# A change to a kernel

A Trainium2 kernel in raw Bass. Each change is traced through the code before it is run; then its result is given, and at the end why.

## The inputs

From the reference program:

~~~python
D_MODEL = 1024
BATCH = 1
SEQ = 512
DEPTH = 2
GRID_W = 64
CTX_LEN = 256
HEAD_DIM = 64
A_HEADS = D_MODEL // 128
A_KV_HEADS = A_HEADS // 4
A_GROUP = A_HEADS // A_KV_HEADS
B_HEADS = D_MODEL // 256
B_VDIM = 2 * HEAD_DIM
A_WIDTH = A_HEADS * HEAD_DIM
B_WIDTH = B_HEADS * B_VDIM
D_MIX = A_WIDTH + B_WIDTH
A_Q = A_HEADS * HEAD_DIM
A_KV = A_KV_HEADS * HEAD_DIM
B_QK = B_HEADS * 2 * HEAD_DIM
B_V = B_HEADS * B_VDIM
COL_SIZES = (A_Q, A_KV, A_KV, B_QK, B_QK, B_V)
D_IN = sum(COL_SIZES)
D_FF = ((8 * D_MODEL // 3 + 127) // 128) * 128
CONV_W = 3
Q_BLOCK = 128
ROPE_THETA = 10000.0
EPS = 1e-6
kernel_name = "hybrid_gqa_diffattn_convffn_dit"
_drawn_inputs = setup_inputs
def setup_inputs(seed: int = 0) -> dict:
    key = jax.random.key(seed)
    ks = jax.random.split(key, 24)
    f32 = jnp.float32
    nrm = lambda k, shape, s: jax.random.normal(k, shape, f32) * s
    return {
        "x": nrm(ks[0], (BATCH, SEQ, D_MODEL), 1.0),
        "c": nrm(ks[1], (BATCH, D_MODEL), 1.0),
        "ctx": nrm(ks[2], (BATCH, CTX_LEN, D_MODEL), 1.0),
        "c_ctx": nrm(ks[3], (D_MODEL,), 1.0),
        "w_ada": nrm(ks[4], (DEPTH, D_MODEL, 6 * D_MODEL), 0.3 * D_MODEL ** -0.5),
        "b_ada": nrm(ks[5], (DEPTH, 6 * D_MODEL), 0.02),
        "g_attn": 1.0 + nrm(ks[6], (DEPTH, D_MODEL), 0.02),
        "w_in": nrm(ks[7], (DEPTH, D_MODEL, D_IN), D_MODEL ** -0.5),
        "g_qa": 1.0 + nrm(ks[8], (DEPTH, HEAD_DIM), 0.02),
        "g_ka": 1.0 + nrm(ks[9], (DEPTH, HEAD_DIM), 0.02),
        "lam_q1": nrm(ks[10], (DEPTH, HEAD_DIM), 0.1),
        "lam_k1": nrm(ks[11], (DEPTH, HEAD_DIM), 0.1),
        "lam_q2": nrm(ks[12], (DEPTH, HEAD_DIM), 0.1),
        "lam_k2": nrm(ks[13], (DEPTH, HEAD_DIM), 0.1),
        "g_sub": 1.0 + nrm(ks[14], (DEPTH, B_VDIM), 0.02),
        "w_o": nrm(ks[15], (DEPTH, D_MIX, D_MODEL), D_MIX ** -0.5),
        "g_ffn": 1.0 + nrm(ks[16], (DEPTH, D_MODEL), 0.02),
        "w_up": nrm(ks[17], (DEPTH, D_MODEL, 2 * D_FF), D_MODEL ** -0.5),
        "conv_w": nrm(ks[18], (DEPTH, CONV_W, 2 * D_FF), CONV_W ** -0.5),
        "conv_b": nrm(ks[19], (DEPTH, 2 * D_FF), 0.02),
        "w_down": nrm(ks[20], (DEPTH, D_FF, D_MODEL), D_FF ** -0.5),
        "g_final": 1.0 + nrm(ks[21], (D_MODEL,), 0.02),
    }
def setup_inputs(seed=0):
    import zlib
    import numpy as np
    out = dict(_drawn_inputs(seed))
    spreads = {}
    factors = {'g_attn': 8.0,
     'g_qa': 8.0,
     'g_ka': 8.0,
     'lam_q1': 8.0,
     'lam_k1': 8.0,
     'lam_q2': 4.483,
     'lam_k2': 3.747,
     'g_sub': 8.0,
     'g_ffn': 8.0,
     'conv_b': 8.0,
     'g_final': 2.742}
    for name, (base, spread) in spreads.items():
        noise = np.random.default_rng([zlib.crc32(name.encode()), seed]).standard_normal(out[name].shape)
        drawn = base * np.exp(spread * noise) if base else spread * noise
        out[name] = __import__('jax').numpy.asarray(drawn.astype(out[name].dtype))
    for name, factor in factors.items():
        out[name] = (out[name] * factor).astype(out[name].dtype)
    return out
~~~

## The kernel

This version passes the check below. Parts that the changes do not touch are left out, as marked.

~~~python
import math
from contextlib import ExitStack
import concourse.bass as bass
from concourse import mybir
D = 1024
DEPTH = 2
SEQ, CTX = 512, 256
TOK = SEQ + CTX
GRID_W = 64
P = 128
HD = 64
KT = D // P
A_HEADS, A_KV, B_HEADS = D // 128, D // 512, D // 256
FF_TILES = ((8 * D // 3 + 127) // 128)
EPS = 1e-6
# ... lines 16 to 21 left out
B_TILE = 6
HEADS = B_TILE - 1
QUAD, BLOCK = 32, 256
N_BLOCKS = TOK // BLOCK
HEAD_ROWS = QUAD * N_BLOCKS
LAYER_UNITS = IN_TILES + KT + 2 * FF_TILES + len(PARTS) * KT
N_UNITS = DEPTH * LAYER_UNITS
RAW, RING = 2, 4
# ... lines 30 to 33 left out
FIRST_GROUP = 4
# ... lines 35 to 42 left out
ADA_PER_PAIR = [1, 2, 2]
ADA_IN_DOWN = [KT, KT, KT // 2]
ADA_MIXED = MID_END + PARTS[0] + KT
# ... lines 46 to 52 stand in the diff
S_IDENT, S_ONES = 0, 128
S_BADA = 256
S_GATTN = S_BADA + DEPTH * N_ADA
S_GFFN = S_GATTN + DEPTH * KT
S_GFIN = S_GFFN + DEPTH * KT
S_CONV = S_GFIN + KT
S_GSUB = S_CONV + DEPTH * 2 * FF_TILES * 4
S_GQ = S_GSUB + DEPTH
S_GK = S_GQ + DEPTH
# ... lines 62 to 68 stand in the diff
    return [(0, SEQ), (SEQ, TOK)] if l < DEPTH - 1 else [(0, SEQ)]
def unit0(l):
    return l * LAYER_UNITS
def in_unit(l, u):
    return unit0(l) + u
def wo_unit(l):
    return unit0(l) + IN_TILES
def half_unit(l, d, second):
# ... lines 77 to 82 stand in the diff
    return up_unit(l, part) + 2 * PARTS[part]
def bank_of(c):
    return 2 * ((c % LAYER_UNITS - IN_TILES) % 4)
# ... lines 86 to 105 left out
def mixing_plan(l, counts):
    ops = []
    def op(eng, kind, us, pos, need, **kw):
        x = dict(kw, eng=eng, kind=kind, us=us, pos=pos, need=[n for n in need if n is not None], l=l)
        ops.append(x)
        return x
    groups = token_groups(l)
    a_order = [(g, j, half) for j in range(A_HEADS // 2) for g in range(len(groups)) for half in range(2 - g)]
    items = []
    for g, j, half in a_order:
        t0 = groups[g][0] + half * 256
        items.append(dict(kind="A", g=g, j=j, t0=t0, t1=t0 + 256, lanes=4))
    n_a = len(items)
    for b in range(B_HEADS):
        for g, (t0, t1) in enumerate(groups):
            items.append(dict(kind="B", g=g, j=b, t0=t0, t1=t1, lanes=(t1 - t0) // P))
    for n, it in enumerate(items):
# ... lines 123 to 126 left out
    at_b = [next(it["n"] for it in items if it["kind"] == "B" and it["j"] == b) for b in range(B_HEADS)]
# ... lines 128 to 142 left out
    plan = dict(l=l, items=items, units=units)
    for y in units:
# ... lines 145 to 147 left out
        else:
            w = windows[(u - B_TILE) // 3]
            at = spread(*w, 4)[(u - B_TILE) % 3:][:1] * 3
            step = (w[1] - w[0]) / 3
# ... lines 152 to 155 left out
    def project(y):
        u = y["u"]
        y["slices"] = []
        for g, (t0, t1) in enumerate(y["groups"]):
# ... lines 160 to 163 left out
            else:
# ... lines 165 to 167 left out
                for k, at in zip(ks, pos):
                    need = list(before.values()) + [y.get("WL")]
# ... lines 170 to 191 left out
        before = rope_free.get(u < 12)
# ... lines 193 to 321 left out
    def attention(it):
        nonlocal n_pair, slot, prev_pair, n_t, prev_item
        n = it["n"]
        B = it["kind"] == "B"
# ... lines 326 to 338 left out
        for qi, qt in enumerate(it["qt"]):
            at = n - 1 + (qi + .2) / nq
            need = [k["LO"], q["LO"]]
# ... lines 342 to 348 left out
            for m in range(2):
# ... lines 350 to 352 left out
                need = [mx]
# ... lines 354 to 390 left out
        nt = len(it["kt"])
        cols = it["lanes"] * P
        it["cols"] = cols
        for j, kt in enumerate(it["kt"]):
            tid = n_t
            n_t += 1
            need = list(it["PS"]) if j == 0 else [it["T"][-1]]
# ... lines 398 to 408 left out
            need = [lo, it["V"][-1] if it["V"] else None, v["VL"][-1]]
# ... lines 410 to 416 left out
        need = [it["V"][-1]]
# ... lines 418 to 444 left out
    for it in items:
# ... lines 446 to 448 left out
    at = at_b[3] - .9
    o_split = {}
    for k in (2, 3, 0, 1):
        need = [it["done"] for it in a_items] + [a_items[-1]["S"][-1]]
        if k < 2:
            need.append(units[-1]["AD"])
# ... lines 455 to 460 stand in the diff
        n = len(jobs)
        start = [jobs[-1]["EA"]] if jobs else list(bank[7].values())
        for i, (dt, need, what) in enumerate(chunks):
            last = op("PE", kind, dt, 1000 + n + .01 * i, start + need + ([last] if last else []), job=n, what=what,
# ... lines 465 to 470 left out
    unit_job = {}
    for d in part_tiles(l):
# ... lines 473 to 477 left out
        unit_job[u] = x["part"]
        if d % 2:
            c = wo_unit(l) + RING + u
            wh = op("ACT", "WH", 1.06, 700 + d, [x["last"]], c=c, P=x["last"])
            wl = op("POOL", "WL", 2.45, 700 + d, [wh], c=c, WH=wh)
# ... lines 483 to 489 stand in the diff
    now = dict.fromkeys(engines, 0.)
    order = {e: [] for e in engines}
# ... lines 492 to 527 left out
def backbone(nc, x_in, cc_in, small_in, lam_in, tab_in, first_in, ada_in, w_in, out, x_spill, c_spill):
# ... lines 529 to 535 left out
    KB = 1024
    R_X = base
    R_H = R_X + 32 * KB
    R_QKV = R_H + 48 * KB
    R_O = R_QKV + 54 * KB
# ... lines 541 to 543 left out
    at = [R_SMALL]
    def place(name, shape, dt, offset):
        return nc.alloc_sbuf_tensor_at(name, shape, dt, offset=offset)
    def small(name, shape, dt=f32):
        n = 4
        for s in shape[1:]:
            n *= s
        a = place(name, shape, dt, at[0])
        at[0] += -(-n // 32) * 32
        return a
# ... lines 554 to 561 left out
    qa_lo = [place(f"qa_lo{j}", [P, TOK], f32r, R_QKV + (15 + 6 * j) * KB) for j in range(4)]
    a_raw = [place(f"a_raw{u}", [P, TOK], f32, R_QKV + (36 + 3 * u) * KB) for u in range(B_TILE)]
    a_sq = [place(f"a_sq{i}", [P, TOK], f32, R_X + (12 + 3 * i) * KB) for i in range(2)]
    head_r = place("head_r", [HEAD_ROWS, BLOCK], f32, R_X + 18 * KB)
# ... lines 566 to 571 stand in the diff
    qb_hi = [place(f"qb_hi{b}", [P, TOK], f32r, R_QKV + (b_home[b] + 6) * KB) for b in range(B_HEADS)]
    qb_lo = [place(f"qb_lo{b}", [P, TOK], f32r, R_QKV + (b_home[b] + 9) * KB) for b in range(B_HEADS)]
    vb_hi = [place(f"vb_hi{b}", [P, TOK // P, P], f32r, R_QKV + (b_home[b] + 12) * KB) for b in range(B_HEADS)]
    vb_lo = [place(f"vb_lo{b}", [P, TOK // P, P], f32r, R_QKV + (b_home[b] + 15) * KB) for b in range(B_HEADS)]
# ... lines 576 to 578 left out
    straight = [place(f"straight{i}", [P, SEQ], f32, rope_at[i]) for i in range(2)]
    swapped = [place(f"swapped{i}", [P, SEQ], f32, rope_at[i] + 2 * KB) for i in range(2)]
    c_bc = place("c_bc", [P, 2, D], f32, R_X + 24 * KB)
    sqsum = place("sqsum", [P, TOK], f32, R_QKV + 48 * KB)
# ... lines 583 to 589 stand in the diff
    a_lo = place("a_lo", [P, 8, TOK], f32r, R_QKV + 24 * KB)
    o_sb = place("o_sb", [P, KT, TOK], f32, R_O)
    conv_g = place("conv_g", [P, TOK], f32, R_O)
# ... lines 593 to 616 left out
    sm = small("sm", [P, S_END])
# ... lines 618 to 629 left out
    nb = small("nb", [P, 8])
    rs = small("rs", [P, 8])
    ri = small("ri", [P, 8])
    rl = small("rl", [P, 8])
# ... lines 634 to 641 stand in the diff
    def c_held(s):
        return ps[:, 4 + 2 * s:6 + 2 * s, :].rearrange("p a b -> p (a b)")
# ... lines 644 to 653 left out
    ident = sm[:, S_IDENT:S_IDENT + P]
    ones = sm[:, S_ONES:S_ONES + P]
    ctx = ExitStack()
    with ctx:
        ps = ctx.enter_context(nc.psum_tensor("ps", [P, 8, 512], f32))
        def sem(name):
            return ctx.enter_context(nc.semaphore(name))
# ... lines 661 to 693 left out
        head_sd_done = sem("head_sd_done")
        head_r_done = sem("head_r_done")
# ... lines 696 to 701 stand in the diff
        qk_lo_done = sem("qk_lo_done")
        v_turned = sem("v_turned")
# ... lines 704 to 725 left out
        o_copied = sem("o_copied")
        o_added = sem("o_added")
        osq_done = sem("osq_done")
        o_normed = sem("o_normed")
# ... lines 730 to 732 left out
        sqsum_done = sem("sqsum_done")
        ss_done = sem("ss_done")
# ... lines 735 to 740 stand in the diff
        h_hi_done = sem("h_hi_done")
        h_lo_done = sem("h_lo_done")
# ... lines 743 to 774 left out
        def wait_unit(e, c, i=0):
# ... lines 776 to 778 left out
            elif r < IN_TILES + RING:
                e.wait_ge(part_done, parts_before(l) + plans[l]["unit_job"][r - IN_TILES])
            elif r < IN_TILES + KT:
                wait_tile(e, wo_unit(l) + 2 * (r - IN_TILES - RING) + 1)
# ... lines 783 to 795 left out
        def wait_output(e, it):
            if it["kind"] == "A":
                e.wait_ge(o_added, it["OA"]["no"])
            else:
                e.wait_ge(o_copied, it["OC"]["no"])
# ... lines 801 to 804 left out
        def n_tiles(groups):
            return sum((b - a) // P for a, b in groups)
# ... lines 807 to 821 left out
        def part_out(j, c, i):
            _, t0, t1 = parts_of(j)[i]
            at = 512 - (t1 - t0) if i == 0 and len(norms[j]) == 1 else 0
            return ps[:, bank_of(c) + i, at:at + t1 - t0]
        def tile_out(l, c, g):
            t0, t1 = token_groups(l)[g]
            if l == DEPTH - 1 and c - up_unit(l, 0) < RING - 1:
                return ps[:, bank_of(c):bank_of(c) + 2, :].rearrange("p a b -> p (a b)")[:, 512 - SEQ // 2:512 + SEQ // 2]
# ... lines 830 to 840 stand in the diff
        def stat_base(s):
# ... lines 842 to 847 stand in the diff
            def load_unit(c, i=0, first=False):
                if not first:
# ... lines 850 to 874 left out
            sp.dma_start(sm[:, :], small_in).then_inc(small_loaded, 16)
            sp.dma_start(lamv[:, :, :, :].rearrange("p l a k -> p (l a k)"), lam_in).then_inc(small_loaded, 16)
            n_first = FIRST_ADA // FIRST_GROUP
            def load_first(g):
                dst = ada_first[:, g * FIRST_GROUP:(g + 1) * FIRST_GROUP, :].rearrange("p a k -> p (a k)")
                for h in range(2):
                    half = slice(h * FIRST_GROUP * D // 2, (h + 1) * FIRST_GROUP * D // 2)
                    sp.dma_start(dst[:, half], first_in[g, :, half]).then_inc(first_ada_loaded[2 * g + h], 16)
# ... lines 883 to 949 left out
        def _(pool):
# ... lines 951 to 1005 left out
        def _(pe):
            def spread_stats(s, cols, pieces):
                for k, (bank, col) in enumerate(pieces):
                    r = n_r[:, cols + k:cols + k + 1].broadcast_to([P, P])
                    pe.wait_ge(scales_done, stat_index(s) + 1)
                    nc.tensor.matmul(ps[:, bank, col:col + P], r, ident, start=True, stop=True).then_inc(spread_done, 1)
# ... lines 1012 to 1018 left out
                spread_stats(("norm", 0, 0), 0, [(6 + t // 4, (t % 4) * P) for t in range(n_tiles(norms[0]))])
            def part_stats(j, i):
                _, t0, t1 = parts_of(j)[i]
# ... lines 1022 to 1027 left out
            def part_spread(j, i):
                _, t0, t1 = parts_of(j)[i]
# ... lines 1030 to 1085 left out
            def mixing(plan):
# ... lines 1087 to 1113 left out
                def head_squares(x):
# ... lines 1115 to 1119 left out
                    sel = sm[:, S_SEL + n * QUAD:S_SEL + (n + 1) * QUAD]
# ... lines 1121 to 1125 left out
                def head_factors(x):
# ... lines 1127 to 1136 left out
                    for b in range(y["width"] // BLOCK):
                        g, at = divmod(b * BLOCK, SEQ)
                        pair = 2 * (N_BLOCKS * y["place"] + b)
                        rows = hot[:, pair:pair + 2, :].rearrange("p m a -> p (m a)")
# ... lines 1141 to 1173 left out
                def turn(x):
# ... lines 1175 to 1179 left out
                    else:
                        pe.wait_ge(head_normed, last_no(plan["FM"]))
# ... lines 1182 to 1185 left out
                def values(x):
                    it, tid, j, kt = x["it"], x["tid"], x["j"], x["kt"]
                    first, last = j == 0, j == len(it["kt"]) - 1
                    if first:
                        if it["prev"]:
                            wait_output(pe, it["prev"])
                        else:
                            pe.wait_ge(head_normed, last_no(plan["FM"]))
                        pe.wait_ge(v_lo_done, it["v"]["VL"][-1]["no"])
                    pe.wait_ge(pt_lo_done, x["LOT"]["no"])
# ... lines 1196 to 1212 left out
                def output_early(x):
# ... lines 1214 to 1219 left out
                    for k in x["what"]:
                        pe.wait_ge(oa_lo_done, plan["o_split"][k]["no"])
# ... lines 1222 to 1227 left out
                for x in plan["order"]["PE"]:
# ... lines 1229 to 1240 left out
                    elif x["kind"] == "T":
                        turn(x)
# ... lines 1243 to 1267 stand in the diff
                pe.wait_ge(w_lo_done, c + 1)
                for k in ks:
                    if second:
                        pe.wait_ge(o_lo_done, sub_oh[l] + (k + 1) * len(groups))
                    else:
                        pe.wait_ge(oa_lo_done, plans[l]["o_split"][k]["no"])
                    for g, (t0, t1) in enumerate(groups):
                        mm = three(ps[:, bank_of(wo_unit(l) + d) + g, 0:t1 - t0], half_weights(l, d, k, second),
                                   half_output(k, second, t0, t1), k == 0 and (not second or d >= FIRST_OUT[l]),
                                   k == PART_A - 1 and second)
                if ks[-1] == PART_A - 1:
                    mm.then_inc(unit_done if second else part_done, 1)
# ... lines 1280 to 1298 left out
            def first_units(c, n, norm):
                for j in range(n):
                    pe.wait_ge(w_lo_done, c + j + 1)
                    pe.wait_ge(tail_read, TAIL * (norm - 1) + j + 1)
                for i, (g, t0, t1) in enumerate(parts_of(norm)):
# ... lines 1304 to 1306 left out
                    for k in range(KT):
                        pe.wait_ge(h_lo_done, h_no(norm, k, i) + 1)
# ... lines 1309 to 1371 left out
            for l in range(DEPTH):
                groups = token_groups(l)
                if l == 0:
                    first_modulation()
                first_tiles(l)
# ... lines 1377 to 1383 stand in the diff
                    turns, c = n // 2, up_unit(l, part)
                    if part == 0:
# ... lines 1386 to 1403 left out
        def _(act):
            A = nc.scalar.activation
            step = Steps(act, act_step)
            def unit_hi(c, i=0):
                if c >= RING:
                    wait_unit(act, c - RING, i)
                act.wait_ge(w_loaded[c % RAW], 32 * i + 16 * (c // RAW + 1))
                A(w_hi[:, c % RING, :], w_raw[:, c % RAW, :], ACT.Copy).then_inc(w_hi_done, 1)
# ... lines 1412 to 1418 stand in the diff
                A(n_sd[:, dst:dst + cols], ps[:, bank, src:src + cols], ACT.Sqrt, bias=eps[:, :], scale=1.0 / width) \
                    .then_inc(sd_done, 1)
            def part_sd(j, i):
                _, t0, t1 = parts_of(j)[i]
# ... lines 1423 to 1430 left out
            def piece_hi(q):
# ... lines 1432 to 1436 left out
                A(first_hi[q % HI_RING][:, :], w[:, p * PIECE:(p + 1) * PIECE], ACT.Copy).then_inc(first_hi_done, 1)
            def copy_row(g):
                act.wait_ge(first_used, 1 + g * PIECES)
                width = FIRST_GROUP * P
                A(mod_row[:, g * width:(g + 1) * width], ps[0:4, g, 0:width], ACT.Copy).then_inc(mod_row_copied, 1)
# ... lines 1442 to 1454 left out
                stats_sd(("norm", 0, 0), (5, 0, 0), n_tiles(norms[0]), D)
# ... lines 1456 to 1467 left out
            def conditioning(k):
# ... lines 1469 to 1476 left out
                if k == 5:
                    A(c_held(0), c_bc[:, 0, :], ACT.Copy).then_inc(c_held_done, 1)
                if k == KT - 1:
                    A(c_held(1), c_bc[:, 1, :], ACT.Copy).then_inc(c_held_done, 1)
            def tail_hi(c, j):
# ... lines 1482 to 1489 left out
                for n in range(TAIL):
                    act.wait_ge(tail_read, TAIL * (j - 1) + n + 1)
# ... lines 1492 to 1509 left out
            def sqrt_table():
                A(act_scrap[:, :], sm[:, 0:1], ACT.Sqrt)
# ... lines 1512 to 1515 left out
            def square_part(j, i, n):
                _, t0, t1 = parts_of(j)[i]
                d = KT - TAIL + n
                square_x(d, j, t0, t1, squares_base(j) + d + i * TAIL)
            def mixing(plan):
# ... lines 1521 to 1580 left out
                def exponentials(x):
# ... lines 1582 to 1590 left out
                    else:
                        dst = p_sb[:, it["slots"][x["lane"]], 0:k]
                        before = it["freed"][x["lane"]]
                        if before:
                            act.wait_ge(turned, before["T"][-1]["no"])
                        elif it["n"] == 1:
                            act.wait_ge(head_spread, last_no(plan["SP"]))
# ... lines 1598 to 1602 left out
                def turned_hi(x):
                    it, tid = x["it"], x["tid"]
                    n = it["cols"]
                    act.wait_ge(turned, x["T"]["no"])
# ... lines 1607 to 1610 left out
                    A(pt_hi[tid % TURNS][:, 0:n], ps[:, 4 + tid % TURNS, 0:n], ACT.Copy).then_inc(pt_hi_done, 1)
                def output(x):
                    it, n = x["it"], x["it"]["cols"]
                    act.wait_ge(pv_done, x["V"]["no"])
                    if it["kind"] == "A":
                        r = slice(HD * (it["j"] % 2), HD * (it["j"] % 2) + HD)
                        dst = o_sb[r, it["j"] // 2:it["j"] // 2 + 3:2, it["t0"]:it["t1"]]
                        A(dst, ps[0:HD, 6, 0:n].rearrange("p (m t) -> p m t", m=2), ACT.Copy).then_inc(o_copied, 1)
                    else:
# ... lines 1620 to 1623 left out
                        A(o_sb[:, 4 + it["j"], it["t0"]:it["t1"]], ps[:, 6, 0:n], ACT.Copy).then_inc(o_copied, 1)
                def early_hi(x):
                    k = x["k"]
                    act.wait_ge(o_added, plan["last_a"]["OA"]["no"])
                    for m in range(2):
                        act.wait_ge(scores_done[m], plan["last_a"]["S"][-1]["no"])
                    if k < 2:
                        act.wait_ge(roped_done, units[-1]["AD"]["no"])
                    T = groups[-1][1]
                    A(oh[:, k, 0:T], o_sb[:, k, 0:T], ACT.Copy).then_inc(oa_hi_done, 1)
                def part_out_copy(x):
# ... lines 1635 to 1640 left out
                    A(part_o[:, d - FIRST_OUT[l], t0:t1], ps[:, 7, 0:t1 - t0], ACT.Identity, bias=zero[:, :],
                      scale=mod[:, x["g"], gate:gate + 1]).then_inc(part_copied, 1)
                for x in plan["order"]["ACT"]:
                    kind = x["kind"]
                    if kind == "WH":
                        unit_hi(x["c"])
                    elif kind == "OH":
# ... lines 1648 to 1653 stand in the diff
                        A(head_r[:, :], ps[0:HEAD_ROWS, squares_bank, 0:BLOCK], ACT.Sqrt, bias=eps[0:HEAD_ROWS, :], scale=1.0 / HD) \
                            .then_inc(head_sd_done, 1)
                    elif kind == "RH":
                        act.wait_ge(head_r_done, plan["SR"]["no"])
                        A(head_hi[:, :], head_r[:, :], ACT.Copy).then_inc(head_hi_done, 1)
# ... lines 1659 to 1677 left out
            A(silu_wide[:, :, 0:2], silu_cols[:, :, :], ACT.Copy).then_inc(silu_hi_done, 1)
# ... lines 1679 to 1681 left out
            for l in range(DEPTH):
                groups = token_groups(l)
                T = groups[-1][1]
# ... lines 1685 to 1689 left out
                else:
                    act.wait_ge(x_spilled, 16)
                    act.dma_start(x_sb[:, :, 0:SEQ], x_spill).then_inc(x_loaded, 16)
# ... lines 1693 to 1707 stand in the diff
                    act.wait_ge(o_normed, sub_sq[l] + k - 3)
                    output_hi(k)
                if FIRST_OUT[l] > 2:
                    unit_hi(wo_unit(l) + 2 * RING - 1)
                for d in range(KT - TAIL):
                    act.wait_ge(bank_read, evac_index(wo_unit(l) + d) + 1)
                    square_x(d, 2 * l + 1, 0, T, squares_base(2 * l + 1) + d)
                    if d % 2:
                        unit_hi(up_unit(l, 0) + d // 2)
                tail_hi(wo_unit(l) + KT - TAIL, 2 * l + 1)
                for part, n in enumerate(PARTS):
                    pair0 = l * FF_TILES + sum(PARTS[:part])
                    A(act_scrap[:, :], sm[:, 0:1], ACT.Silu)
                    def pairs(i, s=0, part=part, pair0=pair0, groups=groups, T=T, l=l):
                        for half in range(2 * s, 2 * s + 2):
                            for gv, buf in enumerate((conv_g, conv_v)):
# ... lines 1724 to 1726 left out
                                act.wait_ge(a_lo_done, 2 * i + (pair0 + half + 1))
                                for g, (t0, t1) in enumerate(groups):
                                    ins = A(buf[:, t0:t1], tile_out(l, c, g), ACT.Identity,
                                            bias=sm[:, bass.ds(8 * i + (wcol + 3), 1)],
                                            scale=sm[:, bass.ds(8 * i + (wcol + 1), 1)])
                                ins.then_inc(conv_started, 1)
                                unit_hi(c + RING, i)
                            act.wait_ge(bank_read, 4 * i + (evac_index(up_unit(l, part) + 2 * half) + 1))
                            A(conv_g[:, 0:T], conv_g[:, 0:T], ACT.Silu).then_inc(silu_done, 1)
                            act.wait_ge(prod_done, 2 * i + (pair0 + half + 1))
                            A(a_hi[:, 2 * i + half, 0:T], conv_g[:, 0:T], ACT.Copy).then_inc(a_hi_done, 1)
# ... lines 1738 to 1760 left out
        def _(dve):
            V = nc.vector
            step = Steps(dve, dve_step)
# ... lines 1764 to 1802 left out
            def ada_late(part):
                c = MID_ADA + sum(MID_LATE[:part])
                for n in range(c, c + MID_LATE[part]):
                    for s in range(2):
                        ada_stream(n, s)
# ... lines 1808 to 1841 left out
            def stats_scales(s, at, cols):
                dve.wait_ge(sd_done, stat_index(s) + 1)
                V.reciprocal(n_r[:, at:at + cols], n_sd[:, at:at + cols]).then_inc(scales_done, 1)
# ... lines 1845 to 1851 left out
            def add_part(j, i, n):
                _, t0, t1 = parts_of(j)[i]
                d = KT - TAIL + n
                add_squares(d, t0, t1, squares_base(j) + d + i * TAIL)
            def part_scales(j, i):
                _, t0, t1 = parts_of(j)[i]
# ... lines 1858 to 1861 left out
            def part_scaled(j, i, k):
                g, t0, t1 = parts_of(j)[i]
                if j == len(norms) - 1:
                    scale, dst, done = sm[:, S_GFIN + k:S_GFIN + k + 1], y_sb[:, k, t0:t1], y_done
                else:
                    gs = gs1 if j % 2 == 0 else gs2
                    scale, dst, done = gs[:, g, k:k + 1], ht[:, k % 2, t0:t1], ht_done
# ... lines 1869 to 1965 left out
            def mixing(plan):
# ... lines 1967 to 2019 left out
                def reciprocal(x):
                    sid = x["sid"]
                    dve.wait_ge(exp_done, x["EX"]["no"])
                    if x["before"]:
                        dve.wait_ge(scaled_done, x["before"]["no"])
                    V.reciprocal(ri[:, sid % 8:sid % 8 + 1], rs[:, sid % 8:sid % 8 + 1]).then_inc(recip_done, 1)
# ... lines 2026 to 2041 left out
                def output_add(x):
                    it, n = x["it"], x["it"]["cols"]
                    dve.wait_ge(o_copied, it["OC"]["no"])
# ... lines 2045 to 2048 left out
                def early_lo(x):
                    k = x["k"]
                    T = token_groups(l)[-1][1]
# ... lines 2052 to 2055 left out
                for x in plan["order"]["DVE"]:
# ... lines 2057 to 2064 left out
                    elif kind == "SR":
                        dve.wait_ge(head_sd_done, plan["SD"]["no"])
                        V.reciprocal(head_r[:, :], head_r[:, :]).then_inc(head_r_done, 1)
                    elif kind == "RL":
                        dve.wait_ge(head_hi_done, plan["RH"]["no"])
                        V.scalar_tensor_tensor(head_both[:, :], head_hi[:, :].bitcast(f32), sm[0:HEAD_ROWS, S_HALF:S_HALF + 1],
                                               head_r[:, :], ALU.mult, ALU.add).then_inc(head_both_done, 1)
# ... lines 2072 to 2089 left out
                    else:
                        output_add(x)
            step.mark(V.memset(eps[:, :], EPS))
# ... lines 2093 to 2098 stand in the diff
                                                lamv[:, l, 2 * n, :], lamv[:, l, 2 * n + 1, :], 1.0, 0.0,
                                                ALU.mult, ALU.add, lamw[:, 2 * l + n:2 * l + n + 1]))
            V.tensor_scalar(gsub[:, 0:1], sm[:, S_GSUB:S_GSUB + 1], 1.0 - LAM_INIT[0], None, ALU.mult) \
# ... lines 2102 to 2113 left out
            for l in range(DEPTH):
                groups = token_groups(l)
                T = groups[-1][1]
                nt = n_tiles(groups)
                one = sm[0:HEAD_ROWS, S_HOT:S_HALF].rearrange("p (n o) -> p n o", o=1)
# ... lines 2119 to 2150 stand in the diff
                        xs = x_sb[:, x_col, t0:t1]
                        ins = V.scalar_tensor_tensor(xs, ps[:, bank_of(c) + g, 0:t1 - t0],
                                                     mod[:, g, l * N_ADA + gate + x_col:l * N_ADA + gate + x_col + 1],
                                                     xs, ALU.mult, ALU.add)
# ... lines 2155 to 2166 left out
                for d in range(KT - TAIL):
                    if d >= FIRST_OUT[l]:
                        dve.wait_ge(part_added, sum(KT - n for n in FIRST_OUT[:l]) + d - FIRST_OUT[l] + 1)
# ... lines 2170 to 2178 left out
                dve.wait_ge(part_added, sum(KT - n for n in FIRST_OUT[:l + 1]))
                add_squares(KT - TAIL - 1, 0, T, squares_base(2 * l + 1) + KT - TAIL - 1)
                tail(wo_unit(l) + KT - TAIL, 2 * KT, 2 * l + 1)
                for part, n in enumerate(PARTS):
# ... lines 2183 to 2185 left out
                    def pairs(i, s=0, part=part, pair0=pair0, l=l, groups=groups, T=T, ada0=ada0,
                              per_pair=per_pair):
                        for half in range(2 * s, 2 * s + 2):
                            for gv, buf in enumerate((conv_g, conv_v)):
                                c = up_unit(l, part) + 2 * half + gv
                                wcol = S_CONV + (l * 2 * FF_TILES + gv * FF_TILES + sum(PARTS[:part]) + half) * 4
                                dve.wait_ge(conv_started, 4 * i + (2 * (pair0 + half) + gv + 1))
                                for tap in range(2):
# ... lines 2194 to 2203 left out
                                    if tap == 0:
                                        step.wait()
                                ins.then_inc(bank_read, 1)
                            dve.wait_ge(silu_done, 2 * i + (pair0 + half + 1))
# ... lines 2208 to 2210 left out
                            dve.wait_ge(a_hi_done, 2 * i + (pair0 + half + 1))
                            V.tensor_tensor(a_lo[:, 2 * i + half, 0:T], conv_g[:, 0:T],
                                            a_hi[:, 2 * i + half, 0:T].bitcast(f32), ALU.subtract).then_inc(a_lo_done, 1)
# ... lines 2214 to 2253 left out
def kernel(x, c, ctx, c_ctx, w_ada, b_ada, g_attn, w_in, g_qa, g_ka, lam_q1, lam_k1, lam_q2, lam_k2,
# ... lines 2255 to 2277 left out
    sm = np.zeros((P, S_END), f)
# ... lines 2279 to 2287 left out
    sm[:, S_GQ:S_GK] = np.tile(np.asarray(g_qa).T, (2, 1))
    sm[:, S_GK:S_SEL] = np.tile(np.asarray(g_ka).T, (2, 1))
    half = QUAD // 2
    for n in range(HEADS):
        for m in range(2):
            row = 2 * n + m
            for at in (row, half + row):
                sm[m * HD:(m + 1) * HD, S_SEL + n * QUAD + at] = 1
                for b in range(N_BLOCKS):
# ... lines 2297 to 2302 stand in the diff
    ada_order = np.arange(DEPTH * N_ADA)
    ada_order[ADA_MIXED:ADA_MIXED + 2 * PARTS[1]] = \
        (ADA_MIXED + np.arange(2 * PARTS[1])).reshape(2, PARTS[1]).T.reshape(-1)
# ... lines 2306 to 2312 left out
    for l in range(DEPTH):
        cols = [np.arange(ak, ak + P), np.arange(av, av + P)]
# ... lines 2315 to 2342 left out
~~~

## The check

Each version is built for the chip and then run in the instruction-level simulator with its race detector on. The run must end, and the outputs must be finite and agree with the reference within bounds. A version can fail by a data race, a semaphore race, a deadlock, NaN or inf, wrong values, a read of memory that it has not written, or a refusal by the build. The simulator fills memory that was never written with NaN and refuses most reads of bytes that still belong to an earlier tile. The race detector takes semaphore waits and drains, with what follows from them, as order. Queue order serves between TensorE's matmuls and transposes, except in the row-tile case below; on another engine it does not order a compute instruction's write after an earlier compute instruction's read, whatever the distance. It also counts as data races, when nothing orders them, two engines on one PSUM bank and 32-partition quadrant, reads included; two matmuls from different row tiles of one tiling mode into one bank and quadrant; and two Pool instructions in which different Q7 cores both read or both write the same 16 partitions, the cores being counted from each operand's start partition. A wait on an engine's compute instruction covers its earlier compute instructions. Most reads of SBUF or PSUM bytes last written under another tensor's name are refused, padding included.

## Change 1, to the kernel above

~~~diff
--- before.py
+++ after.py
@@ -46,7 +46,7 @@
 TAIL = 4
 STATS_AT, SPREAD_AT = 2, 4
 MID_SLOTS = 4
-MID_LATE = [3, 3, 1, 1, 1, 1]
+MID_LATE = [1, 3, 2, 2, 1, 1]
 FIRST_OUT = [4, 2]
 PART_A = KT // 2
 LAM_INIT = [0.8 - 0.6 * math.exp(-0.3 * l) for l in range(DEPTH)]
@@ -62,7 +62,8 @@
 S_SEL = S_GK + DEPTH
 S_HOT = S_SEL + HEADS * QUAD
 S_HALF = S_HOT + 2 * HEADS * N_BLOCKS
-S_C = S_HALF + 1
+S_ROW = S_HALF + 1
+S_C = S_ROW + QUAD + B_HEADS - 1
 S_END = S_C + 2 * KT
 LAM_COLS = DEPTH * 4 * HD
 def token_groups(l):
@@ -77,6 +78,8 @@
     return wo_unit(l) + (RING + d // 2 if second else (d - FIRST_OUT[l]) // 2 % RING)
 def part_tiles(l):
     return range(FIRST_OUT[l], KT)
+def first_order(l):
+    return [0, 2, 1, 3] if FIRST_OUT[l] > 2 else [0, 1]
 def up_unit(l, part):
     return wo_unit(l) + KT + sum(2 * n + KT for n in PARTS[:part])
 def down_unit(l, part):
@@ -455,6 +458,12 @@
         oh = op("ACT", "OH", .85 if l < DEPTH - 1 else .62, at + .01 * k, need, k=k)
         o_split[k] = op("DVE", "OL", .95 if l < DEPTH - 1 else .69, at + .01 * k, [oh, last_proj], k=k, OH=oh)
     plan["last_a"] = a_items[-1]
+    heads = [[it for it in items if it["kind"] == "B" and it["j"] == b] for b in range(B_HEADS)]
+    plan["heads"] = heads
+    for b in range(B_HEADS - 1):
+        op("ACT", "QS", .85 if l < DEPTH - 1 else .62, at_b[3] + .3 + .05 * b,
+           [it["done"] for it in heads[b] + heads[B_HEADS - 2]], b=b)
+    op("ACT", "TB", 1.5, 499, [t["LOT"]["need"][0] for it in heads[-1] for t in it["T"]])
     jobs, n_part = [], [0]
     def job(kind, chunks, evac, us, **kw):
         last = None
@@ -483,7 +492,7 @@
             if l == 0:
                 op("SP", "LU", .1, 0, [wl], c=c + RAW)
     for d in range(1, FIRST_OUT[l], 2):
-        unit_job[half_unit(l, d, False) - wo_unit(l)] = n_part[0] + d + 1
+        unit_job[half_unit(l, d, False) - wo_unit(l)] = n_part[0] + max(first_order(l).index(x) for x in (d - 1, d)) + 1
     plan["unit_job"], plan["jobs"] = unit_job, len(jobs)
     plan["parts"], plan["o_split"] = n_part[0], o_split
     engines = ["PE", "ACT", "DVE", "POOL", "SP"]
@@ -566,6 +575,10 @@
     head_hi = place("head_hi", [HEAD_ROWS, BLOCK], f32r, R_X + 19 * KB)
     head_both = place("head_both", [HEAD_ROWS, BLOCK], f32r, R_X + 20 * KB)
     hot = place("hot", [HEAD_ROWS, 2 * HEADS * N_BLOCKS, HD], f32r, R_O)
+    sum_eps = place("sum_eps", [P, TOK // P, QUAD], f32, R_QKV + 33 * KB)
+    sub_r = place("sub_r", [HEAD_ROWS, BLOCK], f32, R_QKV + 30 * KB)
+    sub_hi = place("sub_hi", [HEAD_ROWS, BLOCK], f32r, R_QKV + 31 * KB)
+    sub_both = place("sub_both", [HEAD_ROWS, BLOCK], f32r, R_QKV + 32 * KB)
     b_home = [36, 12, 36, 12]
     kb_hi = [place(f"kb_hi{b}", [P, TOK], f32r, R_QKV + (b_home[b] + 0) * KB) for b in range(B_HEADS)]
     kb_lo = [place(f"kb_lo{b}", [P, TOK], f32r, R_QKV + (b_home[b] + 3) * KB) for b in range(B_HEADS)]
@@ -583,7 +596,7 @@
     h_hi = place("h_hi", [P, KT, TOK], f32r, R_H)
     h_lo = place("h_lo", [P, KT, TOK], f32r, R_H + 24 * KB)
     y_sb = place("y_sb", [P, KT, SEQ], f32, R_H)
-    osq = place("osq", [P, 2, TOK], f32, R_QKV + 48 * KB)
+    osq = place("osq", [P, B_HEADS, TOK], f32, R_QKV + 42 * KB)
     oh = place("oh", [P, KT, TOK], f32r, R_QKV)
     ol = place("ol", [P, KT, TOK], f32r, R_QKV + 24 * KB)
     a_hi = place("a_hi", [P, 8, TOK], f32r, R_QKV)
@@ -634,8 +647,7 @@
     n_sd = small("n_sd", [P, 24])
     n_r = small("n_r", [P, 24])
     first_sum = small("first_sum", [P, 24])
-    sum_eps = small("sum_eps", [P, 24])
-    sub_ss = small("sub_ss", [P, 24])
+    hot_cols = small("hot_cols", [HEAD_ROWS, 2 * HEADS * N_BLOCKS], f32r)
     assert at[0] <= nc.sbuf_usable_end, (at[0], nc.sbuf_usable_end)
     def ada_place(c):
         return ada_b[c % 2], c_bc, ada_junk
@@ -696,6 +708,7 @@
         head_hi_done = sem("head_hi_done")
         head_both_done = sem("head_both_done")
         hot_done = sem("hot_done")
+        hot_cols_done = sem("hot_cols_done")
         head_spread = sem("head_spread")
         head_normed = sem("head_normed")
         qk_hi_done = sem("qk_hi_done")
@@ -735,6 +748,11 @@
         sd_done = sem("sd_done")
         sum_eps_done = sem("sum_eps_done")
         sub_ss_done = sem("sub_ss_done")
+        sub_sd_done = sem("sub_sd_done")
+        sub_r_done = sem("sub_r_done")
+        sub_hi_done = sem("sub_hi_done")
+        sub_both_done = sem("sub_both_done")
+        sub_spread = sem("sub_spread")
         scales_done = sem("scales_done")
         spread_done = sem("spread_done")
         ht_done = sem("ht_done")
@@ -830,11 +848,9 @@
             return ps[:, bank_of(c) + g, 0:t1 - t0]
         stat_order = [("norm", 0, 0)]
         for l in range(DEPTH):
-            stat_order += [("sub", l, 0)] + [("norm", 2 * l + n, i) for n in (1, 2) for i in range(2)]
+            stat_order += [("norm", 2 * l + n, i) for n in (1, 2) for i in range(2)]
         def stat_tiles(s):
-            kind, j, i = s
-            if kind == "sub":
-                return 4 * n_tiles(token_groups(j))
+            _, j, i = s
             return n_tiles(norms[0]) if j == 0 else (parts_of(j)[i][2] - parts_of(j)[i][1]) // P
         def stat_index(s):
             return stat_order.index(s)
@@ -842,6 +858,8 @@
             return sum(stat_tiles(r) for r in stat_order[:stat_index(s)])
         sub_oh = [sum((KT - PART_A) * len(token_groups(k)) for k in range(l)) for l in range(DEPTH)]
         sub_sq = [sum(4 for k in range(l)) for l in range(DEPTH)]
+        sub_banks = [[6, 2, 6, 6], [6, 7, 4, 6]]
+        sub_reads = [[None, None, 0, 2], [None, None, None, 0]]
         block = ctx.enter_context(nc.Block())
         @block.sync
         def _(sp):
@@ -1243,25 +1261,58 @@
                     else:
                         values(x)
             def sub_stats(l):
-                nt = n_tiles(token_groups(l))
-                output_part(l, 0, False)
-                for b in range(B_HEADS):
-                    pe.wait_ge(osq_done, sub_sq[l] + b + 1)
+                groups = token_groups(l)
+                nt = n_tiles(groups)
+                blocks = nt * P // BLOCK
+                def eps_rows():
+                    pe.wait_ge(sum_eps_done, 2 * l + 2)
                     for t in range(nt):
-                        mm = nc.tensor.matmul(ps[:, 5, b * nt + t:b * nt + t + 1], osq[:, b % 2, t * P:(t + 1) * P],
-                                              ones[:, 0:1], start=True, stop=True)
-                    mm.then_inc(ss_done, 1)
-                output_part(l, 1, False)
+                        b, half = divmod(t, BLOCK // P)
+                        nc.tensor.matmul(ps[b * QUAD:(b + 1) * QUAD, 5, half * P:(half + 1) * P],
+                                         sum_eps[:, t, :], ident, start=False, stop=False)
+                def squares(n):
+                    pe.wait_ge(osq_done, sub_sq[l] + n + 1)
+                    sel = sm[:, S_ROW + B_HEADS - 1 - n:S_ROW + B_HEADS - 1 - n + QUAD]
+                    for b in range(blocks):
+                        mm = nc.tensor.matmul(ps[b * QUAD:(b + 1) * QUAD, 5, 0:BLOCK], sel,
+                                              osq[:, n, b * BLOCK:(b + 1) * BLOCK], start=n == 0, stop=n == B_HEADS - 1)
+                    if n == B_HEADS - 1:
+                        mm.then_inc(sub_ss_done, 1)
+                def factors(n):
+                    pe.wait_ge(hot_cols_done, 1)
+                    pe.wait_ge(sub_both_done, l + 1)
+                    if sub_reads[l][n] is not None:
+                        pe.wait_ge(o_normed, sub_sq[l] + sub_reads[l][n] + 1)
+                    for b in range(blocks):
+                        g, at = divmod(b * BLOCK, SEQ)
+                        c = 2 * (N_BLOCKS * (n // 2) + b) + n % 2
+                        mm = nc.tensor.matmul(ps[:, sub_banks[l][n] + g, at:at + BLOCK],
+                                              hot_cols[0:blocks * QUAD, c:c + 1].broadcast_to([blocks * QUAD, P]),
+                                              sub_both[0:blocks * QUAD, :], start=True, stop=True)
+                    mm.then_inc(sub_spread, 1)
+                for n in range(B_HEADS - 1):
+                    squares(n)
+                eps_rows()
+                output_part(l, 0, False, range(2))
+                squares(B_HEADS - 1)
+                output_part(l, 0, False, range(2, PART_A))
                 pe.wait_ge(part_copied, copies_before(l + 1))
-                for b in range(B_HEADS):
-                    if b >= 1:
-                        pe.wait_ge(o_normed, sub_sq[l] + b)
-                    spread_stats(("sub", l, 0), b * nt, [(6 + t // 4, (t % 4) * P) for t in range(nt)])
-                    if FIRST_OUT[l] > 2:
-                        output_part(l, 2, False, [b])
                 if FIRST_OUT[l] > 2:
+                    factors(0)
+                    factors(1)
+                    output_part(l, 2, False, range(2))
+                    factors(2)
+                    output_part(l, 2, False, range(2, PART_A))
+                    pe.wait_ge(o_normed, sub_sq[l] + 2)
+                    output_part(l, 1, False, range(2))
+                    factors(3)
+                    output_part(l, 1, False, range(2, PART_A))
                     pe.wait_ge(o_normed, sub_sq[l] + B_HEADS)
                     output_part(l, 3, False)
+                else:
+                    output_part(l, 1, False)
+                    for n in range(B_HEADS):
+                        factors(n)
             def output_part(l, d, second, ks=range(PART_A)):
                 groups = token_groups(l)
                 c = half_unit(l, d, second)
@@ -1377,7 +1428,10 @@
                 mixing(plans[l])
                 sub_stats(l)
                 first = wo_unit(l)
-                for d in range(KT - TAIL):
+                for k in range(PART_A):
+                    for d in range(2):
+                        output_part(l, d, True, [k])
+                for d in range(2, KT - TAIL):
                     output_part(l, d, True)
                 tail_units(first + KT - TAIL, PART_A, None, 2 * l + 1)
                 for part, n in enumerate(PARTS):
@@ -1412,7 +1466,7 @@
             def stats_sd(s, at, cols, width):
                 ss_no, k = {}, 0
                 for r in stat_order:
-                    k += B_HEADS if r[0] == "sub" else 1
+                    k += 1
                     ss_no[r] = k
                 bank, src, dst = at
                 act.wait_ge(ss_done, ss_no[s])
@@ -1648,6 +1702,13 @@
                         early_hi(x)
                     elif kind == "EA":
                         part_out_copy(x)
+                    elif kind == "QS":
+                        for it in plan["heads"][x["b"]] + plan["heads"][B_HEADS - 2]:
+                            act.wait_ge(o_copied, it["OC"]["no"])
+                        A(osq[:, x["b"], 0:groups[-1][1]], o_sb[:, 4 + x["b"], 0:groups[-1][1]], ACT.Square) \
+                            .then_inc(osq_done, 1)
+                    elif kind == "TB":
+                        sqrt_table()
                     elif kind == "SD":
                         squares_bank = 3 if l == 0 else 4
                         act.wait_ge(head_ss_done, last_no(plan["ST"]))
@@ -1693,15 +1754,14 @@
                 def output_hi(k):
                     for g, (t0, t1) in enumerate(groups):
                         A(oh[:, k, t0:t1], o_sb[:, k, t0:t1], ACT.Copy).then_inc(o_hi_done, 1)
-                sqrt_table()
                 act.wait_ge(o_copied, last_item["OC"]["no"])
-                for b in range(B_HEADS):
-                    if b >= 2:
-                        act.wait_ge(ss_done, 1 + (B_HEADS + 4) * l + b - 1)
-                    A(osq[:, b % 2, 0:T], o_sb[:, 4 + b, 0:T], ACT.Square).then_inc(osq_done, 1)
+                b = B_HEADS - 1
+                A(osq[:, b, 0:T], o_sb[:, 4 + b, 0:T], ACT.Square).then_inc(osq_done, 1)
+                rows = n_tiles(groups) * P // BLOCK * QUAD
                 act.wait_ge(sub_ss_done, l + 1)
-                cols = B_HEADS * n_tiles(groups)
-                A(n_sd[:, 0:cols], sub_ss[:, 0:cols], ACT.Sqrt, scale=1.0 / P).then_inc(sd_done, 1)
+                A(sub_r[0:rows, :], ps[0:rows, 5, 0:BLOCK], ACT.Sqrt, scale=1.0 / P).then_inc(sub_sd_done, 1)
+                act.wait_ge(sub_r_done, l + 1)
+                A(sub_hi[0:rows, :], sub_r[0:rows, :], ACT.Copy).then_inc(sub_hi_done, 1)
                 for c in range(wo_unit(l) + RING + (KT - FIRST_OUT[l]) // 2, wo_unit(l) + RING + KT // 2 - (FIRST_OUT[l] > 2)):
                     unit_hi(c)
                 for k in range(4, KT):
@@ -2093,6 +2153,7 @@
             V.memset(zero[:, :], 0.0).then_inc(a_lo_done, 1)
             V.memset(silu_wide[:, :, :].bitcast(f32), 0.0).then_inc(silu_cleared, 1)
             dve.wait_ge(small_loaded, 32)
+            V.tensor_copy(hot_cols[:, :], sm[0:HEAD_ROWS, S_HOT:S_HALF]).then_inc(hot_cols_done, 1)
             for l in range(DEPTH):
                 for n in range(2):
                     step(V.tensor_tensor_reduce(ht[:, 0, 0:HD],
@@ -2119,32 +2180,36 @@
                 dve.wait_ge(h_lo_done, h_no(2 * l, KT - 1, 1) + 1)
                 V.tensor_copy(hot[:, :, :], one.broadcast_to([HEAD_ROWS, 2 * HEADS * N_BLOCKS, HD])).then_inc(hot_done, 1)
                 mixing(plans[l])
-                s = ("sub", l, 0)
                 def o_lo(k):
                     for g, (t0, t1) in enumerate(groups):
                         dve.wait_ge(o_hi_done, sub_oh[l] + (k - PART_A) * len(groups) + g + 1)
                         V.tensor_tensor(ol[:, k, t0:t1], o_sb[:, k, t0:t1], oh[:, k, t0:t1].bitcast(f32),
                                         ALU.subtract).then_inc(o_lo_done, 1)
                 cols = B_HEADS * nt
-                V.scalar_tensor_tensor(sum_eps[:, 0:cols], first_sum[:, 0:cols], P * EPS, first_sum[:, 0:cols],
-                                       ALU.mult, ALU.mult).then_inc(sum_eps_done, 1)
+                step(V.memset(sum_eps[:, 0:nt, :], 1.0))
+                for half in range(2):
+                    rows = sum_eps[:, 0:nt, half * QUAD // 2:half * QUAD // 2 + B_HEADS]
+                    sums = first_sum[:, 0:cols].rearrange("p (n t) -> p t n", t=nt)
+                    V.scalar_tensor_tensor(rows, sums, P * EPS, sums, ALU.mult, ALU.mult).then_inc(sum_eps_done, 1)
                 if l == 0:
                     ada_late(0)
-                dve.wait_ge(ss_done, 1 + sum(B_HEADS + 4 for _ in range(l)) + B_HEADS)
-                dve.wait_ge(sum_eps_done, l + 1)
-                V.tensor_tensor(sub_ss[:, 0:cols], ps[:, 5, 0:cols], sum_eps[:, 0:cols], ALU.add).then_inc(sub_ss_done, 1)
-                stats_scales(s, 0, cols)
-                if l == 0:
-                    ada_late(1)
+                rows = nt * P // BLOCK * QUAD
+                dve.wait_ge(sub_sd_done, l + 1)
+                V.reciprocal(sub_r[0:rows, :], sub_r[0:rows, :]).then_inc(sub_r_done, 1)
+                dve.wait_ge(sub_hi_done, l + 1)
+                V.scalar_tensor_tensor(sub_both[0:rows, :], sub_hi[0:rows, :].bitcast(f32), sm[0:rows, S_HALF:S_HALF + 1],
+                                       sub_r[0:rows, :], ALU.mult, ALU.add).then_inc(sub_both_done, 1)
                 for b in range(B_HEADS):
-                    dve.wait_ge(spread_done, stat_base(s) + (b + 1) * nt)
+                    dve.wait_ge(sub_spread, sub_sq[l] + b + 1)
                     for g, (t0, t1) in enumerate(groups):
                         ins = V.scalar_tensor_tensor(o_sb[:, 4 + b, t0:t1], o_sb[:, 4 + b, t0:t1], gsub[:, l:l + 1],
-                                                     ps[:, 6 + g, 0:t1 - t0], ALU.mult, ALU.mult)
+                                                     ps[:, sub_banks[l][b] + g, 0:t1 - t0], ALU.mult, ALU.mult)
                     ins.then_inc(o_normed, 1)
                     if b >= 1:
                         o_lo(4 + b - 1)
                 o_lo(KT - 1)
+                if l == 0:
+                    ada_late(1)
                 def update(c, gate, x_col):
                     wait_tile(dve, c)
                     for g, (t0, t1) in enumerate(groups):
@@ -2297,6 +2362,8 @@
                     sm[b * QUAD + at, S_HOT + 2 * (N_BLOCKS * n + b) + m] = 1
     for b in range(N_BLOCKS):
         sm[b * QUAD + half:(b + 1) * QUAD, S_HALF] = -1
+    for at in (B_HEADS - 1, QUAD // 2 + B_HEADS - 1):
+        sm[:, S_ROW + at] = 1
     sm[:, S_C:S_END] = cc.reshape(2, KT, P).transpose(2, 1, 0).reshape(P, -1)
     lam = np.stack([np.asarray(v) for v in (lam_q1, lam_k1, lam_q2, lam_k2)], axis=1).reshape(1, -1)
     lam = np.ascontiguousarray(np.broadcast_to(lam, (P, LAM_COLS)))
~~~

### Trace

1. Hunks in order.
- `MID_LATE` becomes [1, 3, 2, 2, 1, 1].
- 35 columns from `S_ROW` enter `sm`.
- `first_order` is added.
- ACT ops `QS` (squares of heads 0 to 2) and `TB` enter the plan.
- `unit_job` for the late pairs follows `first_order`.
- `sum_eps`, `sub_r`, `sub_hi` and `sub_both` stand at R_QKV + 30 to 34 KB; `osq` has four tiles at 42 KB; `hot_cols` is small.
- Six semaphores are added.
- "sub" leaves `stat_order`; `sub_banks` and `sub_reads` are added.
- `sub_stats` is rewritten; the second halves of d = 0, 1 interleave by k.
- `stats_sd` counts one per entry.
- ACT handles `QS`, `TB`, a Sqrt out of bank 5, and `sub_hi`.
- DVE fills `hot_cols` and `sum_eps`, makes the reciprocal and `sub_both`, and reads the new banks; `ada_late(1)` moves to the end.
- The host fills `S_ROW`.

2. Constants. Both `MID_LATE` lists sum to 10. The `S_ROW` ones sit at 3 and 19. For head n the window starts at 3 - n, so the ones fall on rows n and 16 + n. The last window, n = 0, ends at column 35, the size added. The selection is right.

3. Memory. Does `osq` at 42..54 KB overwrite live data? Head 2 has home 36: qb at 42..48, vb at 48..54. `QS` waits `o_copied` for both items of head 2, which follows their value matmuls and so their scores, on PE in program order. Head 3 lives at 12..30 KB. The write is ordered. Later `o_lo(6)` lands on `osq` tile 0 at 42..45, but DVE has by then waited for `sub_spread`, issued after all the squares. Closed by that wait.

4. `sub_r`, `sub_hi`, `sub_both` take 30..33 KB and `sum_eps` takes 33..33.75 KB. Head homes end at 30 or begin at 36. `ol` tiles 2 and 3 would cover 30..36, yet `OL` depends on `last_proj`; where `early_lo` writes is left out. Nothing printed shows a clash.

5. Bank 5 sums. `squares(0)` uses start=True in quadrants b = 0, 1, 2. Per the Trainium skill's PSUM page this clears the bits of that bank and those quadrants only. `eps_rows` then adds with start=False, having waited `sum_eps_done` 2l + 2, and each layer adds 2. Unselected rows get 1.0 from the memset, so Sqrt and reciprocal stay finite. `squares(3)` closes the group and raises `sub_ss_done`, on which ACT waits. The values hold.

6. Factor banks, l = 0. `factors(0)` writes 6, 7; `factors(1)` writes 2, 3; `factors(2)` returns to 6, 7 after `o_normed` 1; d = 1 takes 2, 3 after `o_normed` 2; `factors(3)` takes 6, 7 after `o_normed` 3; d = 3 follows `o_normed` 4. d = 2 takes 4, 5; ACT's read of 5 precedes `sub_both_done`, awaited in `factors(0)`. Each reuse of a bank has a wait.

7. `part_done` numbers. PE now finishes first halves in the order 0, 2, 1, 3. With N parts done in mixing, `unit_job[2]` (d = 0, 1) = N + max(0, 2) + 1 = N + 3, and `unit_job[3]` = N + max(1, 3) + 1 = N + 4. The numbers match PE. The old value for unit 2 was N + 2, met before any spread. Who now waits for N + 3, and how early?

8. ACT, l = 0, after `sub_hi_done`: `for c in range(wo_unit(l) + RING + (KT - FIRST_OUT[l]) // 2, wo_unit(l) + RING + KT // 2 - (FIRST_OUT[l] > 2))`. That runs from wo + 4 + 2 = wo + 6 up to wo + 7, so one call, `unit_hi(wo + 6)`. It calls `wait_unit(act, wo + 2)`. There r = IN_TILES + 2 is below IN_TILES + RING, so ACT waits `part_done` for `unit_job[2]`, that is N + 3. Only afterwards comes `for k in range(4, KT)` with `output_hi(k)`, the producer of `o_hi_done`.

9. PE at that time. d = 0 finishes (N + 1). `factors(0)` and `factors(1)` go out, then half of d = 2, then `factors(2)` after `o_normed` 1, then d = 2 finishes (N + 2). It waits `o_normed` 2 and runs `output_part(l, 1, False, range(2))`. This piece has ks[-1] = 1, not PART_A - 1 = 3, so it raises nothing. Next, `factors(3)`: `sub_reads[0][3]` = 2, so it waits `o_normed` >= 3. The increment to N + 3 comes only from `output_part(l, 1, False, range(2, PART_A))` behind it.

10. DVE at that time. b = 0: waits `sub_spread` 1, `o_normed` becomes 1, no `o_lo`. b = 1: waits 2, `o_normed` becomes 2, then `if b >= 1: o_lo(4 + b - 1)` runs `o_lo(4)`. That waits `o_hi_done` >= sub_oh[0] + 0 + 0 + 1 = 1. b = 2, which would make `o_normed` 3, stands behind it.

11. Can something else break the ring? `o_hi_done` is raised in the printed `output_hi` only; the early copies raise `oa_hi_done`. `part_done` stands at N + 2 with d = 0 and 2 done, and d = 3 comes later on PE. ACT cannot pass `unit_hi(wo + 6)` to reach `output_hi(4)`, since its queue is strict FIFO in the Trainium skill's PSUM page. The ring is ACT (`part_done` N + 3) on PE `factors(3)`, on DVE (`o_normed` 3), on ACT (`o_hi_done` 1). It closes on every schedule.

12. Remaining places. `hot_cols` is written under its own name before use, with `hot_cols_done` awaited. `stat_order` and `stats_sd` drop the sub entries together with the removed `ss_done` increments. For l = 1, `FIRST_OUT` = 2 and d = 1 completes before any factor, so the ring does not form there. `ada_late(1)` sits behind the stuck DVE loop and adds nothing earlier.

13. Forecast: in layer 0, ACT, PE and DVE stop in a three-way wait. No race or bad read is found ahead of it in the printed lines, and the ring does not depend on timing. The run is expected not to end.

Verdict before the run: it deadlocks (chance of passing: 3 in 100).

### Result

The version deadlocked.

~~~text
DeadlockException: Deadlock detected!
simulate(): machine quiescent with 23 timeline(s) still parked — deadlock:
  core 0 I-11047: parked on SemWait { wait: SyncWait { sync_type: semaphore, id: 167, ant_name: Some("part_done"), wait_mode: sem_ge_imm, wait_value: Some(11), wait_reg: None }, receive_overhead_ns: 4 }
  core 0 I-14143: parked on SemWait { wait: SyncWait { sync_type: semaphore, id: 186, ant_name: Some("o_hi_done"), wait_mode: sem_ge_imm, wait_value: Some(1), wait_reg: None }, receive_overhead_ns: 7 }
  core 0 I-306: parked on SemWait { wait: SyncWait { sync_type: semaphore, id: 129, ant_name: Some("ada_used"), wait_mode: sem_ge_imm, wait_value: Some(32), wait_reg: None }, receive_overhead_ns: 0 }
[cut]
~~~

## Trying a fix

Steps 8 to 10 found this. The message's part_done 11 is the N + 3 of step 8, so N is 8, and its o_hi_done 1 is the wait in `o_lo(4)`. Moving the `unit_hi` loop behind every `output_hi(k)` frees DVE and PE first and keeps the unit order.

~~~diff
--- before.py
+++ after.py
@@ -1763,9 +1763,9 @@
                 act.wait_ge(sub_r_done, l + 1)
                 A(sub_hi[0:rows, :], sub_r[0:rows, :], ACT.Copy).then_inc(sub_hi_done, 1)
-                for c in range(wo_unit(l) + RING + (KT - FIRST_OUT[l]) // 2, wo_unit(l) + RING + KT // 2 - (FIRST_OUT[l] > 2)):
-                    unit_hi(c)
                 for k in range(4, KT):
                     act.wait_ge(o_normed, sub_sq[l] + k - 3)
                     output_hi(k)
+                for c in range(wo_unit(l) + RING + (KT - FIRST_OUT[l]) // 2, wo_unit(l) + RING + KT // 2 - (FIRST_OUT[l] > 2)):
+                    unit_hi(c)
                 if FIRST_OUT[l] > 2:
                     unit_hi(wo_unit(l) + 2 * RING - 1)
~~~

`output_hi(4)` needs only `o_normed` 1, so `o_lo(4)` runs, `o_normed` reaches 3, and `factors(3)` and the rest of d = 1 follow. Units wo + 6 and wo + 7 keep their order and their waits. The parked `ada_used` 32 is likely the load order for `ada_late(1)`, which no longer stands behind a stuck loop. The remaining risk is a race or an overlap at 30 to 36 KB that the deadlock hid. Chance of passing: 77 in 100.

The patched version failed with a semaphore race.

~~~text
SemaphoreRace: DVE (I-14186) increments semaphore 133:w_lo_done from 24 to 25 and is not ordered after SP (I-302)'s wait for it >= 24, which can be met by Pool (I-853) (incremented it to 24) and also by this update: on hardware the wait may pass after either.
~~~

### A second try, on top of the first

The first fault is gone: the run now ends in a semaphore race, which the deadlock hid. SP I-302 waits for `w_lo_done` >= 24, counted from Pool's I-853, and DVE I-14186 raises it to 25. With `IN_TILES` = 18 the 25th unit is wo + 6. Nothing orders DVE's increment after SP's wait or Pool's increment. Likely the old order came through `ada_late`: six items there needed a load behind SP's wait, and [1, 3, ...] now takes four. A repair must put Pool's 24 ahead of DVE's 25. DVE's low part is in left-out lines, but it needs `w_hi` of wo + 6, so a wait for `w_lo_done` >= c on ACT before `unit_hi(c)` covers it wherever it stands. The loop covers wo + 7 of layer 1 too.

~~~diff
--- before.py
+++ after.py
@@ -1767,4 +1767,5 @@
                     output_hi(k)
                 for c in range(wo_unit(l) + RING + (KT - FIRST_OUT[l]) // 2, wo_unit(l) + RING + KT // 2 - (FIRST_OUT[l] > 2)):
+                    act.wait_ge(w_lo_done, c)
                     unit_hi(c)
                 if FIRST_OUT[l] > 2:
~~~

Pool's increment to 24 comes before ACT's wait, and DVE's 25 comes after `w_hi_done` for wo + 6, so the later update is ordered after the increments that SP counted. The wait cannot close a ring, since the plan places the earlier `WL` ops in the mixing. The count is c in both layers, if no left-out line defers one. The risk left is another order that the old `MID_LATE` supplied, or a later semaphore race. Chance of passing: 71 in 100.

The patched version passed the check.

The pass confirms that both reported faults are gone; the patched version was not run on a chip. The patch is a cure. It gives up issuing `unit_hi` of wo + 6 ahead of the last `output_hi` calls, though in layer 0 `output_hi(4)` alone had to go first. The second try says that a repair must put Pool's 24 ahead of DVE's 25. That is too strict: an order of DVE's increment after SP's wait would also have served. Layer 1 had no such ring, and its new order and wait were not tested alone. That `ada_late` held the old order, and how `w_hi` reaches DVE's low part, are guesses at left-out lines.

## Why change 1 failed

The rule for the ring comes from the code, with the PSUM page for ACT's strict FIFO: an engine cannot pass its own unmet wait. In the first kernel the same ACT loop was safe, because `output_part(l, 1, False)` came before all spreads. The waits are the kernel's own semaphores, so a chip would hang too.

The second fault has its own rule. Where a wait asks for at least a count, an increment that it did not count is safe when it is ordered after the wait, or after the increments that the wait counted. Two engines raise `w_lo_done`, so a count alone does not tell which of them moved it. Before the change some order covered DVE's increment. It was likely the loads behind `ada_late`: the first two parts of `MID_LATE` took six items and now take four. The change also moved `ada_late(1)` behind the `o_lo` calls, which the second try does not mention. The SP lines and the place of DVE's increment are left out, so the printed lines do not settle which of the two edits removed the order. The added ACT wait states the order directly, so it does not lean on the way `MID_LATE` splits the items or on the place of `ada_late(1)`.

The trace in hindsight. The forecast of a deadlock was right. Steps 7 to 11 decided it, and they hold. The PE wait is the one side of the ring that the printed message does not show. Step 2 checked only that the two `MID_LATE` lists have the same sum. The split also matters if, as is likely, `ada_late` carried the order that the semaphore race then missed; the deadlock hid that race. Step 12 looked at the move of `ada_late(1)` only for the deadlock, and not for an order that its old place may have supplied. Step 4 rested on left-out lines, where `early_lo` writes. The patched version keeps the same places for `sub_r`, `sub_hi`, `sub_both` and `sum_eps`, so the check accepts them there.

To carry over. When a change moves a matrix product behind a new wait, find every engine that waits for its count, here `part_done` through `unit_hi`. Then check that the work queued behind that wait does not feed the new wait. When it moves work between stages, check also which order between other engines' increments that work supplied.
